# A change to a kernel

A Trainium2 kernel in raw Bass. Each change is traced through the code before it is run; then its result is given, and at the end why.

## The inputs

From the reference program:

~~~python
D_MODEL = 1024
BATCH = 1
SEQ = 1024
DEPTH = 1
PLE_DIM = 256
D_MIX = D_MODEL
GLA_WIDTH = D_MIX // 2
GDN_WIDTH = D_MIX - GLA_WIDTH
GLA_HEADS = 4
GLA_DV = GLA_WIDTH // GLA_HEADS
GLA_DK = GLA_DV // 2
GLA_GATE_RANK = 16
GLA_GATE_NORM = 16.0
GDN_HEADS = 4
GDN_DK = GDN_WIDTH // GDN_HEADS
GDN_DV = GDN_WIDTH // GDN_HEADS
GDN_QKV = 2 * GDN_HEADS * GDN_DK + GDN_HEADS * GDN_DV
CONV_WIDTH = 4
CHUNK = 64
N_EXPERTS = 32
TOP_K = 4
D_FF = D_MODEL
SWIGLU_LIMIT = 7.0
SWIGLU_ALPHA = 1.702
MOE_BLOCK = 128
EPS = 1e-6
IN_SPLITS = (GLA_HEADS * GLA_DK, GLA_HEADS * GLA_DK, GLA_WIDTH, GLA_WIDTH, GLA_GATE_RANK,
             GDN_QKV, GDN_WIDTH, GDN_HEADS, GDN_HEADS)
D_IN = 2 * GLA_HEADS * GLA_DK + 2 * GLA_WIDTH + GLA_GATE_RANK + GDN_QKV + GDN_WIDTH + 2 * GDN_HEADS
kernel_name = 'hybrid_gla_gdn_moe_ple_block'
_drawn_inputs = setup_inputs
def setup_inputs(seed: int = 0) -> dict:
    key = jax.random.key(seed)
    ks = jax.random.split(key, 24)
    f32 = jnp.float32
    def nrm(k, shape, scale):
        return jax.random.normal(k, shape, f32) * scale
    def gain(k, shape):
        return 1.0 + 0.02 * jax.random.normal(k, shape, f32)
    dt = jnp.exp(jax.random.uniform(ks[9], (DEPTH, GDN_HEADS), f32, math.log(1e-3), math.log(1e-1)))
    return {
        'x': nrm(ks[0], (BATCH, SEQ, D_MODEL), 1.0),
        'p': nrm(ks[1], (DEPTH, BATCH, SEQ, PLE_DIM), 1.0),
        'g_mix': gain(ks[2], (DEPTH, D_MODEL)),
        'w_in': nrm(ks[3], (DEPTH, D_MODEL, D_IN), D_MODEL ** -0.5),
        'w_gla_gate': nrm(ks[4], (DEPTH, GLA_GATE_RANK, GLA_HEADS * GLA_DK), GLA_GATE_RANK ** -0.5),
        'b_gla_gate': nrm(ks[5], (DEPTH, GLA_HEADS * GLA_DK), 0.1),
        'g_gla_out': gain(ks[6], (DEPTH, GLA_DV)),
        'w_conv': nrm(ks[7], (DEPTH, CONV_WIDTH, GDN_QKV), CONV_WIDTH ** -0.5),
        'gdn_a_log': jnp.log(jax.random.uniform(ks[8], (DEPTH, GDN_HEADS), f32, 1.0, 16.0)),
        'gdn_dt_bias': dt + jnp.log(-jnp.expm1(-dt)),
        'g_gdn_out': gain(ks[10], (DEPTH, GDN_DV)),
        'w_out': nrm(ks[11], (DEPTH, D_MIX, D_MODEL), D_MIX ** -0.5),
        'g_moe': gain(ks[12], (DEPTH, D_MODEL)),
        'w_router': nrm(ks[13], (DEPTH, D_MODEL, N_EXPERTS), D_MODEL ** -0.5),
        'b_router': nrm(ks[14], (DEPTH, N_EXPERTS), 0.01),
        'w_gate_up': nrm(ks[15], (DEPTH, N_EXPERTS, D_MODEL, 2 * D_FF), D_MODEL ** -0.5),
        'b_gate_up': nrm(ks[16], (DEPTH, N_EXPERTS, 2 * D_FF), 0.01),
        'w_down': nrm(ks[17], (DEPTH, N_EXPERTS, D_FF, D_MODEL), D_FF ** -0.5),
        'b_down': nrm(ks[18], (DEPTH, N_EXPERTS, D_MODEL), 0.01),
        'g_ple_in': gain(ks[19], (DEPTH, D_MODEL)),
        'w_ple_gate': nrm(ks[20], (DEPTH, D_MODEL, D_MODEL), D_MODEL ** -0.5),
        'w_ple_proj': nrm(ks[21], (DEPTH, PLE_DIM, D_MODEL), PLE_DIM ** -0.5),
        'g_ple_post': gain(ks[22], (DEPTH, D_MODEL)),
        'g_final': gain(ks[23], (D_MODEL,)),
    }
def setup_inputs(seed=0):
    import zlib
    import numpy as np
    out = dict(_drawn_inputs(seed))
    spreads = {}
    factors = {'b_gate_up': 8.0,
     'b_down': 8.0,
     'g_ple_in': 21.683,
     'g_ple_post': 21.101,
     'g_final': 8.476}
    for name, (base, spread) in spreads.items():
        noise = np.random.default_rng([zlib.crc32(name.encode()), seed]).standard_normal(out[name].shape)
        drawn = base * np.exp(spread * noise) if base else spread * noise
        out[name] = jnp.asarray(drawn.astype(out[name].dtype))
    for name, factor in factors.items():
        out[name] = (out[name] * factor).astype(out[name].dtype)
    return out
~~~

## The kernel

This version passes the check below. Parts that the changes do not touch are left out, as marked.

~~~python
from contextlib import ExitStack, contextmanager
import numpy as np
import concourse.bass as bass
from concourse import mybir
F32 = mybir.dt.float32
F32R = mybir.dt.float32r
BF16 = mybir.dt.bfloat16
I32 = mybir.dt.int32
U32 = mybir.dt.uint32
ALU = mybir.AluOpType
ACT = mybir.ActivationFunctionType
AX = mybir.AxisListType
P = 128
T, D = 1024, 1024
NT, KT = T // P, D // P
C = 64
# ... lines 17 to 20 left out
E, TOPK, FF = 32, 4, 1024
EPS = 1e-6
HALF = 512
C_GQK, C_GV, C_GR, C_GLR, C_QKV, C_DZ, C_DAB = 0, 512, 1024, 1536, 1552, 3088, 3600
NQKV = 12
TAPS = 4
CAP = 192
ROUNDS = -(-T // CAP)
Y_FIRST, Y_ROUND = (E + 1) * CAP, E * CAP
# ... lines 30 to 42 stand in the diff
    i = np.arange(P)
    same = (i[:, None] // C) == (i[None, :] // C)
    k = np.zeros((P, K_END), np.float32)
# ... lines 46 to 52 left out
    for l in range(LEVELS):
        m = 1 << l
        block = (i[:, None] // (2 * m)) == (i[None, :] // (2 * m))
        k[:, K_LEVEL + l * P:K_LEVEL + (l + 1) * P] = block & (i[:, None] % (2 * m) < m) & (i[None, :] % (2 * m) >= m)
    k[:, K_IOTA:K_IOTA + CAP] = np.arange(CAP)
    for t in range(NT):
# ... lines 59 to 64 stand in the diff
def stage_signals(nc, stage):
    sems = []
    def sem(name):
        sems.append(nc.alloc_semaphore(name=f"{stage}_{name}"))
        return sems[-1]
# ... lines 70 to 75 left out
def keep_running(pe, bank, source, times):
    for _ in range(times):
        pe.matmul(bank, source[:, 0:P], source[:, P:P + HALF], start=True, stop=True)
def project(nc, g, sem):
# ... lines 80 to 86 left out
    with ExitStack() as ph:
        def sb(name, shape, dt=F32):
            return ph.enter_context(nc.sbuf_tensor(name, shape, dt))
# ... lines 90 to 97 left out
        ps = ph.enter_context(nc.psum_tensor("project_psum", [P, 8, HALF], F32))
        x_in, w_raw_in = [sem(f"x_in{i}") for i in range(4)], [sem(f"w_piece{i}") for i in range(2)]
        blank = sem("blank_ready")
        ident_in, consts_in, par_in, gain_in = sem("ident_in"), sem("consts_in"), sem("par_in"), sem("gain_in")
        squared, root_done, rs_done, scaled = (sem(n) for n in ("squared", "root_done", "rs_done", "scaled"))
        turned, n_hi_done, norm_ready, par_turned, par_ready = (sem(n) for n in ("x_turned", "norm_hi", "norm_ready", "par_turned", "par_ready"))
# ... lines 104 to 114 left out
        ident = g.k[:, K_ID:K_ID + P]
# ... lines 116 to 125 left out
        rows = [work[:, i, 0:HALF] for i in range(2)]
# ... lines 127 to 130 left out
        block = ph.enter_context(nc.Block())
# ... lines 132 to 521 left out
    first = {"gqk": C_GQK, "qkv": C_QKV, "gv": C_GV, "gr": C_GR, "dz": C_DZ}
# ... lines 523 to 525 left out
    return np.ascontiguousarray(np.concatenate(cols, axis=1).reshape(KT, P, -1, P).transpose(2, 1, 0, 3).reshape(-1, P, D))
# ... lines 527 to 529 left out
        def sb(name, shape, dt=F32):
            return ph.enter_context(nc.sbuf_tensor(name, shape, dt))
# ... lines 532 to 539 left out
        S = sb("gla_states", [P, 2, NC, P])
# ... lines 541 to 544 left out
        ps = ph.enter_context(nc.psum_tensor("gla_psum", [P, 8, HALF], F32))
# ... lines 546 to 549 left out
        score_done, kept = sem("scores"), sem("scores_kept")
# ... lines 551 to 553 left out
        ident = g.k[:, K_ID:K_ID + P]
        block = ph.enter_context(nc.Block())
# ... lines 556 to 788 left out
        def sb(name, shape, dt=F32):
            return ph.enter_context(nc.sbuf_tensor("dn_" + name, shape, dt))
# ... lines 791 to 796 left out
        cuts = sb("level_masks", [P, 1 + LEVELS, C])
# ... lines 798 to 801 left out
        S = sb("state", [P, 2, G])
        stat = sb("stat", [P, 2, NT, NH])
        first_root = sb("first_root", [P, 1])
        ps = ph.enter_context(nc.psum_tensor("dn_psum", [P, 8, HALF], F32))
        wT = E_
        half_rows = [slice(C * r, C * (r + 1)) for r in range(2)]
        ident, tri = g.k[:, K_ID:K_ID + P], g.k[:, K_TRI:K_TRI + P]
# ... lines 809 to 831 left out
        ROWS, QK, KN, VN, TURN = 0, 3, 4, 5, 6
# ... lines 833 to 838 left out
        block = ph.enter_context(nc.Block())
# ... lines 840 to 1150 left out
def route(nc, g, sem):
    with ExitStack() as ph:
        def sb(name, shape, dt=F32):
            return ph.enter_context(nc.sbuf_tensor("rt_" + name, shape, dt))
        w_out = g.ring_b[:, 1:5].rearrange("p s n -> p (s n)").rearrange("p (k n) -> p k n", k=KT)
        w_router = sb("w_router", [P, KT, E])
        xt = sb("x", [P, 2, D])
        xn = sb("xn", [P, 2, D])
# ... lines 1159 to 1165 stand in the diff
        top_e = sb("top_e", [P, NT, 8], U32)
# ... lines 1167 to 1174 left out
        ps = ph.enter_context(nc.psum_tensor("rt_psum", [P, 8, HALF], F32))
        ident = g.k[:, K_ID:K_ID + P]
        w_out_in = [sem(f"w_out_in{i}") for i in range(KT // 2)]
        w_in_s, bc_in, rows_in = sem("router_in"), sem("broadcasts_in"), sem("bias_rows_in")
        x_in, xn_out = [sem(f"x_in{i}") for i in range(2)], [sem(f"xn_out{i}") for i in range(2)]
        b_turned, b_kept = sem("bias_turned"), sem("bias_kept")
        sums_ready = sem("sums_ready")
        proj, summed, squared, rooted, inv_done, normed = (sem(n) for n in ("projected", "summed", "squared", "rooted", "inverse", "normed"))
        turned, kept, logits, logit_sb, top_done, index_done, index_f, hot_done, chosen_done = (sem(n) for n in (
# ... lines 1184 to 1188 left out
        block = ph.enter_context(nc.Block())
        @block.sync
        def _(sp):
# ... lines 1192 to 1195 left out
            sp.dma_start(w_router[:], g.w_router.rearrange("a (k p) n -> p (a k) n", p=P)).then_inc(w_in_s, 16)
# ... lines 1197 to 1203 stand in the diff
                if t >= 2:
                    sp.wait_ge(summed, t - 1)
                    sp.dma_start(xt[:, t % 2], g.x.rearrange("(t p) d -> t p d", p=P)[t]).then_inc(x_in[t % 2], 16)
                if t >= 1:
# ... lines 1208 to 1213 stand in the diff
            for s in xn_out:
                sp.wait_ge(s, 16 * NT // 2)
        @block.tensor
# ... lines 1217 to 1224 stand in the diff
                    pe.wait_ge(summed, t - 1)
                for k in range(KT):
# ... lines 1227 to 1310 left out
        def _(dve):
# ... lines 1312 to 1346 left out
            def place(t):
# ... lines 1348 to 1350 left out
                dve.scalar_tensor_tensor(out=spot[:], in0=ps[:, 7, 0:E], scalar=1.0, in1=chosen[:, t, :], op0=ALU.add, op1=ALU.mult).then_inc(spot_done, 1)
                dve.wait_ge(spot_done, t + 1)
                dve.tensor_scalar(g.place[:, t, 0:E], spot[:], -1.0, None, ALU.add).then_inc(place_done, 1)
            dve.memset(g.place[:, :, E:E + 1], -1.0).then_inc(list_done, 1)
# ... lines 1355 to 1361 stand in the diff
                    norm(t + 2)
# ... lines 1363 to 1368 left out
            with nc.allow_low_precision(reason="whole numbers below 2**24"):
                dve.tensor_reduce(g.count[:, E:E + 1], ps[:, 7, 0:E], AX.X, ALU.max).then_inc(total_done, 1)
RING_A = 7
def ring_slot(g, i):
    return g.ring_a[:, i] if i < RING_A else g.ring_b[:, i - RING_A]
# ... lines 1374 to 1385 stand in the diff
            return ph.enter_context(nc.sbuf_tensor("ex_" + name, shape, dt))
        self.xT = sb("xT", [P, KT, CAP])
        self.hT = sb("hT", [P, FF // P, CAP])
# ... lines 1389 to 1398 stand in the diff
        self.rank = sb("rank", [P, E])
# ... lines 1400 to 1402 left out
        self.order = sb("order", [P, E + 1], I32)
# ... lines 1404 to 1411 stand in the diff
        self.ps = ph.enter_context(nc.psum_tensor("ex_psum", [P, 8, HALF], F32))
# ... lines 1413 to 1421 stand in the diff
        self.act_step = sem("activation_steps")
# ... lines 1423 to 1432 stand in the diff
        self.share_inv, self.share_done = sem("share_inverse"), sem("shares")
        self.filled = sem("round_rows_filled")
        self.ident = g.k[:, K_ID:K_ID + P]
    def dve_find(self, dve, x, e):
# ... lines 1437 to 1472 stand in the diff
        down = lambda a: a.unsqueeze(1).to_broadcast([P, E, E])
        across = lambda a: a.unsqueeze(2).to_broadcast([P, E, E])
# ... lines 1475 to 1490 left out
        with self.nc.allow_low_precision(reason="whole numbers below 2**24, summed in float32"):
# ... lines 1492 to 1515 left out
    def expert_at(self, eng, n, most=E - 1):
        return eng.value_load(self.order[0:1, bass.ds(n, 1)], min_val=0, max_val=most)
    def dve_slots(self, dve):
# ... lines 1519 to 1529 left out
        with self.nc.allow_low_precision(reason="whole numbers below 2**24, summed in float32"):
            dve.tensor_reduce(g.slot[:].rearrange("p t k -> p (t k)"), self.weigh[:].rearrange("p t k e -> p (t k) e"), AX.X,
                              ALU.add).then_inc(self.slot_done, 1)
# ... lines 1533 to 1564 stand in the diff
            w = ring_slot(self.g, slot).rearrange("p (k n) -> p k n", k=KT)
            pe.wait_ge(self.g.w_in_ring[slot], 16 * m + 16)
            for i in range(2):
                for k in range(KT):
                    mm = pe.matmul(self.ps[:, bank, i * CAP:i * CAP + width], w[:, k, i * P:(i + 1) * P], self.xT[:, k, 0:width],
                                   start=(k == 0), stop=(k == KT - 1))
            mm.then_inc(self.gu_done, 1)
    def dve_gate_up(self, dve, m, e, c):
# ... lines 1573 to 1575 left out
        for i in range(2):
            bias = self.g.b_gu[:, bass.ds(e, 1), 2 * c + i:2 * c + i + 1].rearrange("p a b -> p (a b)")
            dve.tensor_scalar(gate[:, i], self.ps[:, gate_bank, i * CAP:(i + 1) * CAP], bias, 7.0, ALU.add, ALU.min).then_inc(self.gu_kept, 1)
        dve.wait_ge(self.gu_done, 8 * m + 2 * c + 2)
        for i in range(2):
            bias = self.g.b_gu[:, bass.ds(e, 1), 8 + 2 * c + i:8 + 2 * c + i + 1].rearrange("p a b -> p (a b)")
# ... lines 1582 to 1589 left out
        dve.tensor_tensor(self.hT[:, 2 * c:2 * c + 2, :], up, gate, ALU.mult).then_inc(self.h_done, 1)
    def act_sigmoid(self, act, m, c):
        act.wait_ge(self.gu_kept, 16 * m + 4 * c + 2 + 8)
# ... lines 1593 to 1657 stand in the diff
                n_reg = eng.alloc_register("n_" + str(eng.engine).split(".")[-1])
# ... lines 1659 to 1668 left out
                if end is not None:
# ... lines 1670 to 1682 stand in the diff
                    following = x.expert_at(sp, e + 1)
                    for i in range(12):
                        if i < 8:
                            sp.wait_ge(x.gu_done, 8 * e + i + 1)
                        else:
# ... lines 1688 to 1694 stand in the diff
                sp.wait_ge(x.gu_done, 8 * (E - 1) + 6)
# ... lines 1696 to 1701 left out
            sp.wait_ge(x.gu_done, 8 * (E - 1) + 4)
# ... lines 1703 to 1821 stand in the diff
                    x.dve_find(dve, e + 1, x.expert_at(dve, e + 1, E))
                    expert = x.expert_at(dve, e)
# ... lines 1824 to 1842 stand in the diff
                dve.wait_ge(x.shifted, r).then_inc(x.shift_seen, 1)
            overflow(dve, body, shift)
def split_product(pe, out, left_hi, left_lo, right_hi, right_lo, tiles, before=None):
# ... lines 1846 to 1852 left out
def finish(nc, g, sem):
    with ExitStack() as ph:
        def sb(name, shape, dt=F32):
            return ph.enter_context(nc.sbuf_tensor("fi_" + name, shape, dt))
        w_gate, w_proj, post, final = g.ple_weights
        w_hi, w_lo = sb("w_gate_hi", [P, KT, D], F32R), sb("w_gate_lo", [P, KT, D], F32R)
        y = [sb("rows", [P, TOPK, D]), g.ring_a[:, 0:2].rearrange("p s (k n) -> p (s k) n", n=D)]
# ... lines 1860 to 1868 left out
        ps = ph.enter_context(nc.psum_tensor("fi_psum", [P, 8, HALF], F32))
        ident = g.k[:, K_ID:K_ID + P]
# ... lines 1871 to 1875 left out
        mixed, turned, h_hi_done, h_lo_done, gated = (sem(n) for n in ("mixed", "turned", "h_hi", "h_lo", "gate_products"))
# ... lines 1877 to 1880 left out
        block = ph.enter_context(nc.Block())
# ... lines 1882 to 2139 left out
    g.w_gate_up = arrays["w_gate_up"].rearrange("a e k n -> (a e) k n")
    g.w_down = arrays["w_down"].rearrange("a e k n -> (a e) k n")
# ... lines 2142 to 2144 left out
    g.b_gate_up, g.b_down, g.g_ple_in, g.w_ple_gate = arrays["b_gate_up"], arrays["b_down"], arrays["g_ple_in"], arrays["w_ple_gate"]
# ... lines 2146 to 2149 left out
    g.xn_dram = nc.dram_tensor("xn_dram", (T, D), F32).ap()
    g.y_dram = nc.dram_tensor("y_dram", (Y_FIRST + (ROUNDS - 1) * Y_ROUND, D), F32).ap()
    with ExitStack() as ctx:
        def sb(name, shape, dt=F32):
            return ctx.enter_context(nc.sbuf_tensor(name, shape, dt))
        g.k = sb("constants", [P, K_END])
        g.eps = sb("eps", [P, 1])
# ... lines 2157 to 2159 left out
        g.w_in_ring = [ctx.enter_context(nc.semaphore(f"expert_weights_in{i}")) for i in range(12)]
# ... lines 2161 to 2219 left out
~~~

## The check

Each version is built for the chip and then run in the instruction-level simulator with its race detector on. The run must end, and the outputs must be finite and agree with the reference within bounds. A version can fail by a data race, a semaphore race, a deadlock, NaN or inf, wrong values, a read of memory that it has not written, or a refusal by the build. The simulator fills memory that was never written with NaN and refuses most reads of bytes that still belong to an earlier tile.

## Change 1, to the kernel above

~~~diff
--- before.py
+++ after.py
@@ -30,13 +30,20 @@
 PASSES = ((192, 2), (182, 1), (174, 1), (168, 1), (158, 1), (152, 2), (146, 3), (142, 2), (134, 6), (128, 3), (124, 2),
           (120, 2), (116, 2), (112, 2), (108, 2))
 NARROW = sum(ranks for columns, ranks in PASSES if columns > P)
+SQ = 32
+QUARTERS = P // SQ
+PIECE = D // QUARTERS
+BLOCKS, BLOCKS_NARROW = CAP // SQ, P // SQ
 LEVELS = 6
 K_ID, K_TRI, K_CHUNK, K_HALF, K_STRICT, K_ONES, K_LEVEL = 0, 128, 256, 384, 640, 768, 896
 K_IOTA = K_LEVEL + LEVELS * P
 K_TOK = K_IOTA + CAP
 K_E = K_TOK + 2 * NT
 K_SPARE = K_E + E
-K_END = K_SPARE + E
+K_BLOCK = K_SPARE + E
+K_QUARTER = K_BLOCK + P // 32
+K_FOLD = K_QUARTER + 1
+K_END = K_FOLD + P
 R_MIX, R_PLE, R_BG, R_GLA, R_GDN, R_CONV = 0, 8, 16, 18, 19, 20
 R_END = R_CONV + TAPS * NQKV
 def constants():
@@ -59,6 +66,9 @@
         k[:, K_TOK + 2 * t] = t * P
         k[:, K_TOK + 2 * t + 1] = i
     k[:, K_E:K_E + E] = np.arange(E)
+    k[:, K_BLOCK:K_BLOCK + P // 32] = (i[:, None] // 32) == np.arange(P // 32)
+    k[:, K_QUARTER] = i // 32
+    k[:, K_FOLD:K_FOLD + P] = 4.0 * ((i[:, None] % 32) == (i[None, :] % 32))
     k[:, K_SPARE:K_SPARE + E] = np.repeat([CAP - columns for columns, _ in PASSES], [ranks for _, ranks in PASSES])
     return k
 @contextmanager
@@ -1159,7 +1169,8 @@
         xnT = sb("xnT", [P, KT, P])
         gain = sb("g_moe", [P, D])
         b_router = sb("b_router", [P, E])
-        rows = xnT[:, 0:6]
+        rows = xnT[:, 0:4]
+        down_rows = ring_slot(g, 7)[0:E, D:2 * D]
         stat = sb("stat", [P, 3, NT])
         logit = sb("logit", [P, NT, E])
         top, neg, hot = g.top, g.neg, g.hot
@@ -1197,7 +1208,7 @@
             sp.dma_start(gain[:], g.g_moe.rearrange("a d -> (a d)").partition_broadcast(P)).then_inc(bc_in, 16)
             sp.dma_start(b_router[:], g.b_router.rearrange("a d -> (a d)").partition_broadcast(P)).then_inc(bc_in, 16)
             sp.dma_start(rows[:, 0:4], g.b_gate_up.rearrange("a e (j c) -> (a e j) c", c=P).rearrange("(q r) c -> r q c", r=P)).then_inc(rows_in, 16)
-            sp.dma_start(rows[:, 4:6], g.b_down.rearrange("a e (j c) -> (a e j) c", c=P).rearrange("(q r) c -> r q c", r=P)).then_inc(rows_in, 16)
+            sp.dma_start(down_rows, g.b_down.rearrange("a e n -> (a e) n")).then_inc(rows_in, 16)
             for i in range(7):
                 sp.dma_start(ring_slot(g, i).rearrange("p (k n) -> p k n", k=KT), weight_source(g, 0, i)).then_inc(g.w_in_ring[i], 16)
             for t in range(NT):
@@ -1208,6 +1219,7 @@
                     sp.wait_ge(normed, t)
                     sp.dma_start(g.xn_dram.rearrange("(t p) d -> t p d", p=P)[t - 1], xn[:, (t - 1) % 2]).then_inc(xn_out[(t - 1) % 2], 16)
             sp.wait_ge(squared, NT)
+            sp.wait_ge(b_turned, 1)
             sp.dma_start(ring_slot(g, 7).rearrange("p (k n) -> p k n", k=KT), weight_source(g, 0, 7)).then_inc(g.w_in_ring[7], 16)
             sp.wait_ge(normed, NT)
             sp.dma_start(g.xn_dram.rearrange("(t p) d -> t p d", p=P)[NT - 1], xn[:, (NT - 1) % 2]).then_inc(xn_out[(NT - 1) % 2], 16)
@@ -1217,8 +1229,10 @@
         def _(pe):
             def turn_biases():
                 pe.wait_ge(rows_in, 32)
-                for q in range(6):
-                    mm = pe.transpose(ps[:, 6 + q // 4, (q % 4) * P:(q % 4 + 1) * P], rows[:, q], ident)
+                for q in range(4):
+                    pe.transpose(ps[:, 6, q * P:(q + 1) * P], rows[:, q], ident)
+                for j in range(KT):
+                    mm = pe.transpose(ps[:, 7, j * E:(j + 1) * E], down_rows.rearrange("e (c j) -> e j c", j=KT)[:, j], ident[0:E, 0:E])
                 mm.then_inc(b_turned, 1)
             def project_tile(t):
                 if t >= 2:
@@ -1355,7 +1369,7 @@
             norm(0)
             dve.wait_ge(b_turned, 1)
             dve.tensor_copy(g.b_gu[:].rearrange("p e j -> p (e j)"), ps[:, 6, :]).then_inc(b_kept, 1)
-            dve.tensor_copy(g.b_dn[:].rearrange("p e j -> p (e j)"), ps[:, 7, 0:2 * P]).then_inc(b_kept, 1)
+            dve.tensor_copy(g.b_dn[:].rearrange("p e j -> p j e"), ps[:, 7, 0:E * KT].rearrange("p (j e) -> p j e", e=E)).then_inc(b_kept, 1)
             norm(1)
             for t in range(NT):
                 if t + 2 < NT:
@@ -1374,12 +1388,12 @@
 def weight_source(g, e, i):
     if i < 8:
         col = (i % 2) * FF + (i // 2) * 256
-        return g.w_gate_up[e].rearrange("(k p) n -> p k n", p=P)[:, :, col:col + 256]
-    return g.w_down[e].rearrange("(k p) n -> p k n", p=P)[:, :, (i - 8) * 256:(i - 7) * 256]
+        return g.w_gate_up[e].rearrange("(p k) n -> p k n", p=P)[:, :, col:col + 256]
+    return g.w_down[e].rearrange("(k p) n -> p k n", p=P)[:, 2 * (i - 8):2 * (i - 7)]
 class Experts:
     GATE_UP = [(0, 1), (2, 3)]
-    DOWN = (4, 5)
-    TURN, LIST = 6, 7
+    DOWN = [(4, 0), (4, CAP), (5, 0), (5, CAP), (6, 0), (6, CAP), (7, P), (7, P + CAP)]
+    SPARE, LIST = 6, 7
     def __init__(self, nc, g, sem, ph):
         self.nc, self.g = nc, g
         def sb(name, shape, dt=F32):
@@ -1389,10 +1403,8 @@
         self.yT = sb("yT", [P, KT, CAP])
         self.step = sb("step", [P, 2, NT, E])
         self.weigh = sb("weigh", [P, NT, TOPK, E])
-        self.rows_a = sb("rows_a", [P, D])
-        self.rows_b = sb("rows_b", [P, D])
-        self.y_a = sb("y_a", [P, D])
-        self.y_b = sb("y_b", [CAP - P, D])
+        self.rows = sb("rows", [P, BLOCKS, PIECE])
+        self.y = sb("y", [P, BLOCKS, PIECE])
         self.pairs = sb("pairs", [P, E, E])
         self.key = sb("key", [P, E])
         self.tally = sb("tally", [P, E])
@@ -1404,8 +1416,10 @@
         self.sorted_count = sb("sorted_count", [P, E], I32)
         self.mark = sb("mark", [P, NT, CAP], BF16)
         self.token = sb("token", [P, 2 * NT], BF16)
-        self.list_a = sb("list_a", [P, 1], U32)
-        self.list_b = sb("list_b", [CAP - P, 1], U32)
+        self.list = sb("list", [P, BLOCKS], U32)
+        self.fold = sb("fold", [P, P], BF16)
+        self.spread_a = sb("spread_a", [P, 2, BLOCKS_NARROW], BF16)
+        self.spread_b = sb("spread_b", [CAP - P, 2, BLOCKS - BLOCKS_NARROW], BF16)
         self.gate = sb("gate", [P, 2, 2, CAP])
         self.up = sb("up", [P, 2, 2, CAP])
         self.sig = sb("sig", [P, 2, 2, CAP])
@@ -1413,9 +1427,9 @@
         self.marked = sem("marked")
         self.list_summed = sem("list_summed")
         self.listed = sem("listed")
-        self.rows_in = [sem("rows_a_in"), sem("rows_b_in")]
-        self.turned = sem("bank6_filled")
-        self.turn_kept = sem("bank6_emptied")
+        self.spread, self.folded = sem("list_spread"), sem("list_folded")
+        self.rows_in = sem("rows_in")
+        self.x_turned, self.y_turned = sem("x_turned"), sem("y_turned")
         self.gu_done = sem("gate_up_done")
         self.gu_kept = sem("gate_up_kept")
         self.sig_done = sem("sigmoid")
@@ -1423,10 +1437,10 @@
         self.h_done = sem("hT")
         self.dn_done = sem("down_done")
         self.yT_kept = sem("yT_kept")
-        self.y_out = [sem("y_a_out"), sem("y_b_out")]
-        self.ready, self.pad_zero, self.y_b_zero = sem("ready"), sem("rows_b_padding"), sem("y_b_zero")
-        self.rows_free, self.bank6_free, self.pass_stored, self.fill_seen, self.shift_seen = (
-            sem(n) for n in ("gather_rows_free", "bank6_free", "pass_stored", "fill_seen", "shift_seen"))
+        self.y_out = sem("y_out")
+        self.ready, self.y_zero = sem("ready"), sem("y_zero")
+        self.rows_free, self.pass_stored, self.fill_seen, self.shift_seen = (
+            sem(n) for n in ("gather_rows_free", "pass_stored", "fill_seen", "shift_seen"))
         self.shifted = sem("places_shifted")
         self.order_step, self.order_ready = sem("order_steps"), sem("order_ready")
         self.slot_step, self.slot_prod, self.slot_done = sem("slot_steps"), sem("slot_products"), sem("slots")
@@ -1437,36 +1451,53 @@
         dve.wait_ge(self.list_summed, x)
         dve.tensor_tensor(self.mark[:], self.g.k[:, K_IOTA:K_IOTA + CAP].unsqueeze(1).to_broadcast([P, NT, CAP]),
                           self.g.place[:, :, bass.ds(e, 1)].to_broadcast([P, NT, CAP]), ALU.is_equal).then_inc(self.marked, 1)
-    def gather(self, pool, x, fill, narrow=False):
-        pool.wait_ge(self.listed, 2 * x + 2)
-        pool.wait_ge(self.turned, fill).then_inc(self.rows_free, 1)
+    def rows_total(self, x, narrow):
         if narrow:
-            pool.indirect_dma_start(out=self.rows_a[:], out_offset=None, in_=self.g.xn_dram,
-                                    in_offset=bass.IndirectOffsetOnAxis(ap=self.list_a[:, 0:1], axis=0)).then_inc(self.rows_in[0], 16)
-            return
-        for rows, index, n in ((self.rows_a[:], self.list_a, 0), (self.rows_b[0:CAP - P, :], self.list_b, 1)):
-            pool.indirect_dma_start(out=rows, out_offset=None, in_=self.g.xn_dram,
-                                    in_offset=bass.IndirectOffsetOnAxis(ap=index[:, 0:1], axis=0)).then_inc(self.rows_in[n], 16)
-    def pe_list(self, pe, x, narrow=False):
+            return 16 * BLOCKS_NARROW * x + 16 * (BLOCKS_NARROW + NARROW * (BLOCKS - BLOCKS_NARROW))
+        return 16 * BLOCKS * x + 16 * BLOCKS
+    def rows_total_late(self, n):
+        return 16 * BLOCKS * n + self.rows_total(E, True) + 16 * BLOCKS
+    def gather(self, pool, x, narrow=False):
+        pool.wait_ge(self.listed, x + 1)
+        pool.wait_ge(self.x_turned, x).then_inc(self.rows_free, 1)
+        for b in range(BLOCKS_NARROW if narrow else BLOCKS):
+            pool.indirect_dma_start(out=self.rows[:, b, :], out_offset=None, in_=self.g.xn_dram.rearrange("t (a n) -> (t a) n", a=QUARTERS),
+                                    in_offset=bass.IndirectOffsetOnAxis(ap=self.list[:, b:b + 1], axis=0)).then_inc(self.rows_in, 16)
+    def pe_list(self, pe, x, kept, narrow=False):
         pe.wait_ge(self.marked, x + 1)
-        pe.wait_ge(self.listed, 2 * x)
+        pe.wait_ge(self.spread, 2 * x)
+        pe.wait_ge(self.yT_kept, kept)
         for width, lo, at in ((P, 0, 0),) if narrow else ((P, 0, 0), (CAP - P, P, 2)):
             for t in range(NT):
                 mm = pe.matmul(self.ps[0:width, self.LIST, at:at + 2], self.mark[:, t, lo:lo + width],
                                self.token[:, 2 * t:2 * t + 2], start=(t == 0), stop=(t == NT - 1))
         mm.then_inc(self.list_summed, 1)
-    def dve_list(self, dve, x, narrow=False, skipped=0):
+    def dve_spread(self, dve, x, narrow=False):
         dve.wait_ge(self.list_summed, x + 1)
-        dve.wait_ge(self.rows_in[0], 16 * x)
+        dve.wait_ge(self.folded, x)
+        block = self.g.k[:, K_BLOCK:K_BLOCK + BLOCKS_NARROW]
+        dve.tensor_tensor(self.spread_a[:], block.unsqueeze(1).to_broadcast([P, 2, BLOCKS_NARROW]),
+                          self.ps[:, self.LIST, 0:2].unsqueeze(2).to_broadcast([P, 2, BLOCKS_NARROW]), ALU.mult).then_inc(self.spread, 2 if narrow else 1)
         if not narrow:
-            dve.wait_ge(self.rows_in[1], 16 * x - 16 * skipped)
-        if narrow:
-            with self.nc.allow_low_precision(reason="token numbers, summed in float32"):
-                dve.tensor_reduce(self.list_a[:, 0:1], self.ps[:, self.LIST, 0:2], AX.X, ALU.add).then_inc(self.listed, 2)
-            return
-        for width, to, at in ((P, self.list_a, 0), (CAP - P, self.list_b, 2)):
-            with self.nc.allow_low_precision(reason="token numbers, summed in float32"):
-                dve.tensor_reduce(to[0:width, 0:1], self.ps[0:width, self.LIST, at:at + 2], AX.X, ALU.add).then_inc(self.listed, 1)
+            n, more = CAP - P, BLOCKS - BLOCKS_NARROW
+            dve.tensor_tensor(self.spread_b[:], block[0:n, 0:more].unsqueeze(1).to_broadcast([n, 2, more]),
+                              self.ps[0:n, self.LIST, 2:4].unsqueeze(2).to_broadcast([n, 2, more]), ALU.mult).then_inc(self.spread, 1)
+    def pe_fold(self, pe, x, narrow=False):
+        pe.wait_ge(self.spread, 2 * x + 2)
+        pe.wait_ge(self.listed, x)
+        for v in range(2):
+            mm = pe.matmul(self.ps[:, self.LIST, 8:8 + BLOCKS_NARROW], self.fold[:], self.spread_a[:, v], start=(v == 0), stop=(v == 1))
+        for v in range(0 if narrow else 2):
+            mm = pe.matmul(self.ps[:, self.LIST, 8 + BLOCKS_NARROW:8 + BLOCKS], self.fold[0:CAP - P, :], self.spread_b[:, v], start=(v == 0), stop=(v == 1))
+        mm.then_inc(self.folded, 1)
+    def dve_list(self, dve, x, landed, narrow=False):
+        dve.wait_ge(self.folded, x + 1)
+        if landed is not None:
+            dve.wait_ge(self.rows_in, landed)
+        quarter = self.g.k[:, K_QUARTER:K_QUARTER + 1]
+        with self.nc.allow_low_precision(reason="token numbers, summed in float32"):
+            n = BLOCKS_NARROW if narrow else BLOCKS
+            dve.tensor_scalar(self.list[:, 0:n], self.ps[:, self.LIST, 8:8 + n], quarter, None, ALU.add).then_inc(self.listed, 1)
     def dve_order(self, dve):
         g, step = self.g, self.order_step
         numbers, spare_at = g.k[:, K_E:K_E + E], g.k[:, K_SPARE:K_SPARE + E]
@@ -1533,32 +1564,16 @@
         dve.reciprocal(g.neg[:, :, 1:2], g.neg[:, :, 1:2]).then_inc(self.share_inv, 1)
         dve.wait_ge(self.share_inv, 1)
         dve.tensor_tensor(g.share[:], g.top[:, :, 0:TOPK], g.neg[:, :, 1:2].to_broadcast([P, NT, TOPK]), ALU.mult).then_inc(self.share_done, 1)
-    def turned_x(self, q):
-        return self.ps[:, self.TURN, 0:2 * CAP] if q < 3 else self.ps[:, self.LIST, 8:8 + 2 * CAP]
-    def turned_x_pair(self, q):
-        first = (self.TURN, 0) if q < 3 else (self.LIST, 8)
-        return self.ps[:, first[0], first[1]:first[1] + CAP + 2 * P]
-    def pe_turn_x(self, pe, x, fill, q, narrow=False, skipped=0):
-        if q == 0:
-            pe.wait_ge(self.rows_in[0], 16 * x + 16)
-            if not narrow:
-                pe.wait_ge(self.rows_in[1], 16 * x + 16 - 16 * skipped)
-        pe.wait_ge(self.turn_kept, fill + (q if q < 3 else 2))
-        into = self.turned_x(q)
-        for i in range(2):
-            k = 2 * q + i
-            mm = pe.transpose(into[:, i * CAP:i * CAP + P], self.rows_a[:, k * P:(k + 1) * P], self.ident)
-            if not narrow:
-                mm = pe.transpose(self.turned_x_pair(q)[:, i * CAP + P:i * CAP + 2 * P], self.rows_b[:, k * P:(k + 1) * P], self.ident)
-        mm.then_inc(self.turned, 1)
-    def act_keep_x(self, act, x, fill, q, after, width=CAP):
-        act.wait_ge(self.turned, fill + q + 1)
-        act.wait_ge(self.gu_done, after)
-        act.copy(self.xT[:, 2 * q:2 * q + 2, 0:width], self.turned_x(q).rearrange("p (i c) -> p i c", i=2)[:, :, 0:width]).then_inc(self.turn_kept, 1)
-    def pe_gate_up(self, pe, m, fill_x, c, width):
+    def dve_turn_x(self, dve, x, landed, after, narrow=False):
+        n = BLOCKS_NARROW if narrow else BLOCKS
+        dve.wait_ge(self.rows_in, landed)
+        dve.wait_ge(self.gu_done, after)
+        dve.transpose(self.xT[:, :, 0:n * SQ].rearrange("p j (b s) -> p j b s", s=SQ),
+                      self.rows[:, 0:n, :].rearrange("p b (r j) -> p j b r", r=SQ)).then_inc(self.x_turned, 1)
+    def pe_gate_up(self, pe, m, turned, c, width):
         gate_bank, up_bank = self.GATE_UP[c % 2]
         if c == 0:
-            pe.wait_ge(self.turn_kept, fill_x)
+            pe.wait_ge(self.x_turned, turned)
         pe.wait_ge(self.gu_kept, 16 * m + 4 * c + 4)
         for half, bank in ((0, gate_bank), (1, up_bank)):
             slot = 2 * c + half
@@ -1593,65 +1608,49 @@
         act.wait_ge(self.act_step, 8 * m + 2 * c + 2)
         act.activation(self.sig[:, c % 2], self.gate[:, c % 2], ACT.Sigmoid, scale=1.702).then_inc(self.sig_done, 1)
     def pe_down(self, pe, m, c, width):
-        w = ring_slot(self.g, 8 + c).rearrange("p (k n) -> p k n", k=KT)
-        bank = self.DOWN[c % 2]
+        w = ring_slot(self.g, 8 + c).rearrange("p (k q j) -> p k j q", k=2, j=KT)
         pe.wait_ge(self.g.w_in_ring[8 + c], 16 * m + 16)
-        pe.wait_ge(self.yT_kept, 8 * m + 2 * c + 2)
-        for k in range(KT):
-            if c == 0 and k % 2 == 0:
-                pe.wait_ge(self.h_done, 4 * m + k // 2 + 1)
-            for i in range(2):
-                mm = pe.matmul(self.ps[:, bank, i * CAP:i * CAP + width], w[:, k, i * P:(i + 1) * P], self.hT[:, k, 0:width],
-                               start=(k == 0 and i == 0), stop=(k == KT - 1), skip_group_check=True)
+        if c == 0:
+            pe.wait_ge(self.yT_kept, 8 * m + 4)
+            pe.wait_ge(self.listed, m + 2)
+        pe.wait_ge(self.h_done, 4 * m + c + 1)
+        for i in range(2):
+            k = 2 * c + i
+            for j, (bank, first) in enumerate(self.DOWN):
+                mm = pe.matmul(self.ps[:, bank, first:first + width], w[:, i, j], self.hT[:, k, 0:width],
+                               start=(k == 0 and j % 2 == 0), stop=(k == KT - 1), skip_group_check=True)
         mm.then_inc(self.dn_done, 1)
-    def act_down(self, act, m, e, c):
-        act.wait_ge(self.dn_done, 4 * m + c + 1)
-        for i in range(2):
-            bias = self.g.b_dn[:, bass.ds(e, 1), 2 * c + i:2 * c + i + 1].rearrange("p a b -> p (a b)")
-            act.activation(self.yT[:, 2 * c + i, :], self.ps[:, self.DOWN[c % 2], i * CAP:(i + 1) * CAP], ACT.Identity,
-                           bias=bias).then_inc(self.yT_kept, 1)
-    def pe_turn_y(self, pe, fill, kept, q, narrow=False):
-        if narrow and q >= 2:
-            return
-        if q == 0:
-            pe.wait_ge(self.yT_kept, kept)
-        if q < 2:
-            pe.wait_ge(self.turn_kept, fill + q)
-        else:
-            pe.wait_ge(self.turn_kept, fill + q).then_inc(self.bank6_free, 1)
-        tokens = slice(0, P) if q < 2 else slice(P, CAP)
-        n = P if q < 2 else CAP - P
-        for i in range(4):
-            mm = pe.transpose(self.ps[0:n, self.TURN, i * P:(i + 1) * P], self.yT[:, 4 * (q % 2) + i, tokens], self.ident)
-        mm.then_inc(self.turned, 3 if narrow and q == 1 else 1)
-    def dve_keep_y(self, dve, y, fill, q, narrow=False):
-        if narrow and q >= 2:
-            return
-        dve.wait_ge(self.turned, fill + q + 1)
-        n, to = (P, self.y_a) if q < 2 else (CAP - P, self.y_b)
-        dve.wait_ge(self.y_out[q // 2], 16 * y + 16)
-        dve.tensor_copy(to[0:n, (q % 2) * HALF:(q % 2 + 1) * HALF], self.ps[0:n, self.TURN, :]).then_inc(self.turn_kept, 3 if narrow and q == 1 else 1)
-    def store(self, sp, fill, dst_a, dst_b, narrow=False):
-        sp.wait_ge(self.turn_kept, fill + 4)
-        sp.dma_start(dst_a, self.y_a[:]).then_inc(self.y_out[0], 16)
-        if narrow:
-            sp.wait_ge(self.turn_kept, fill + 4).then_inc(self.y_out[1], 16)
-            return
-        sp.dma_start(dst_b, self.y_b[:]).then_inc(self.y_out[1], 16)
-DOWN_THEN_TURNS = ((0, (0,)), (1, (1,)), (2, (2, 3)), (3, ()))
+    def act_down(self, act, m, e):
+        act.wait_ge(self.dn_done, 4 * m + 4)
+        act.wait_ge(self.y_turned, m + 1)
+        for j in (6, 7, 0, 1, 2, 3, 4, 5):
+            bank, first = self.DOWN[j]
+            bias = self.g.b_dn[:, bass.ds(e, 1), j:j + 1].rearrange("p a b -> p (a b)")
+            act.activation(self.yT[:, j, :], self.ps[:, bank, first:first + CAP], ACT.Identity, bias=bias).then_inc(self.yT_kept, 1)
+    def dve_turn_y(self, dve, y, narrow=False):
+        n = BLOCKS_NARROW if narrow else BLOCKS
+        dve.wait_ge(self.yT_kept, 8 * y + 4)
+        dve.wait_ge(self.y_out, 16 * QUARTERS * y + 16)
+        dve.transpose(self.y[:, 0:n, :].rearrange("p b (r j) -> p b j r", r=SQ),
+                      self.yT[:, :, 0:n * SQ].rearrange("p j (b s) -> p b j s", s=SQ)).then_inc(self.y_turned, 1)
+    def store(self, sp, y, region, narrow=False):
+        n = BLOCKS_NARROW if narrow else BLOCKS
+        sp.wait_ge(self.y_turned, y + 1)
+        for a in range(QUARTERS):
+            sp.dma_start(region[0:n * SQ, a * PIECE:(a + 1) * PIECE].rearrange("(b s) r -> s b r", s=SQ),
+                         self.y[a * SQ:(a + 1) * SQ, 0:n, :]).then_inc(self.y_out, 16)
 def experts(nc, g, sem):
     with ExitStack() as ph:
         x = Experts(nc, g, sem, ph)
         block = ph.enter_context(nc.Block())
         def rows(region):
-            part = g.y_dram.rearrange("(r n) d -> r n d", n=CAP)[bass.ds(region, 1)].rearrange("a n d -> (a n) d")
-            return part[0:P, :], part[P:CAP, :]
+            return g.y_dram.rearrange("(r n) d -> r n d", n=CAP)[bass.ds(region, 1)].rearrange("a n d -> (a n) d")
         def load(sp, e, i):
             if i < 8:
-                src = g.w_gate_up[bass.ds(e, 1)].rearrange("a (k p) n -> p (a k) n", p=P)[:, :, (i % 2) * FF + (i // 2) * 256:(i % 2) * FF + (i // 2) * 256 + 256]
+                src = g.w_gate_up[bass.ds(e, 1)].rearrange("a (p k) n -> p (a k) n", p=P)[:, :, (i % 2) * FF + (i // 2) * 256:(i % 2) * FF + (i // 2) * 256 + 256]
             else:
-                src = g.w_down[bass.ds(e, 1)].rearrange("a (k p) n -> p (a k) n", p=P)[:, :, (i - 8) * 256:(i - 7) * 256]
-            sp.dma_start(ring_slot(g, i).rearrange("p (k n) -> p k n", k=KT), src).then_inc(g.w_in_ring[i], 16)
+                src = g.w_down[bass.ds(e, 1)].rearrange("a (k p) n -> p (a k) n", p=P)[:, 2 * (i - 8):2 * (i - 7)]
+            sp.dma_start(ring_slot(g, i).rearrange("p (k n) -> p k n", k=KT if i < 8 else 2), src).then_inc(g.w_in_ring[i], 16)
         def overflow(eng, body, start=None, end=None):
             most = eng.value_load(g.count[0:1, E:E + 1], min_val=0, max_val=T)
             with eng.If(most > CAP):
@@ -1670,13 +1669,13 @@
                     end()
         @block.sync
         def _(sp):
-            for r in x.rows_in:
-                sp.wait_ge(r, 16)
+            sp.wait_ge(x.rows_in, x.rows_total(0, False))
             for i in range(8, 12):
                 load(sp, 0, i)
-            sp.wait_ge(x.y_b_zero, 1)
+            sp.wait_ge(x.y_zero, 1)
             unused = g.y_dram[(NARROW + 1) * CAP:Y_FIRST, :].rearrange("(r n) d -> n r d", n=CAP)[P:CAP]
-            sp.dma_start(unused, x.y_b[:].unsqueeze(1).to_broadcast([CAP - P, E - NARROW, D])).then_inc(x.y_out[1], 16)
+            blank = x.y[0:CAP - P, 0:QUARTERS, :].rearrange("p b r -> p (b r)")
+            sp.dma_start(unused, blank.unsqueeze(1).to_broadcast([CAP - P, E - NARROW, D])).then_inc(x.y_out, 16)
             sp.wait_ge(x.order_ready, 1)
             for first, end in ((0, NARROW + 1), (NARROW + 1, E - 1)):
                 with sp.Fori(first, end) as e:
@@ -1688,7 +1687,7 @@
                             sp.wait_ge(x.dn_done, 4 * e + i - 7)
                         load(sp, following, i)
                         if i == 7:
-                            x.store(sp, 8 * e + 4, *rows(e), narrow=first > NARROW)
+                            x.store(sp, e, rows(e), narrow=first > NARROW)
             def load_embedding():
                 w_gate, w_proj, post, final = g.ple_weights
                 sp.dma_start(w_gate, g.w_ple_gate.rearrange("a (k p) n -> p (a k) n", p=P)).then_inc(g.ple_in, 16)
@@ -1703,119 +1702,101 @@
             with sp.If(most <= CAP):
                 load_embedding()
             for y in range(E - 1, E + 1):
-                x.store(sp, 8 * y + 4, *rows(y), narrow=True)
+                x.store(sp, y, rows(y), narrow=True)
             def body(n, r, e):
                 expert = x.expert_at(sp, e)
                 sp.wait_ge(x.dn_done, 4 * n + 4 * E)
                 for i in range(12):
                     load(sp, expert, i)
-                x.store(sp, 8 * n + 8 * (E + 1) + 4, *rows(r * E + e + 1))
-                sp.wait_ge(x.y_out[0], 16 * n + 16 * (E + 3))
-                sp.wait_ge(x.y_out[1], 16 * n + 16 * (E + 3)).then_inc(x.pass_stored, 1)
+                x.store(sp, n + E + 1, rows(r * E + e + 1))
+                sp.wait_ge(x.y_out, 16 * QUARTERS * n + 16 * QUARTERS * (E + 2) + 16).then_inc(x.pass_stored, 1)
             def fill(r):
                 into = g.y_dram[Y_FIRST:, :].rearrange("(r n p) d -> r p n d", r=ROUNDS - 1, p=P)[bass.ds(r - 1, 1)]
                 sp.dma_start(into.rearrange("a p n d -> (a p) n d"),
-                             x.y_a[:].unsqueeze(1).to_broadcast([P, Y_ROUND // P, D])).then_inc(x.filled, 16)
+                             x.y[:, 0:QUARTERS, :].rearrange("p b r -> p (b r)").unsqueeze(1).to_broadcast([P, Y_ROUND // P, D])).then_inc(x.filled, 16)
                 sp.wait_ge(x.filled, 16 * r).then_inc(x.fill_seen, 1)
             overflow(sp, body, fill, load_embedding)
-            for s in x.y_out:
-                sp.wait_ge(s, 16 * (E + 2))
+            sp.wait_ge(x.y_out, 16 * QUARTERS * (E + 1) + 16)
         @block.gpsimd
         def _(pool):
-            pool.memset(x.rows_b[CAP - P:P, :], 0.0).then_inc(x.pad_zero, 1)
-            pool.memset(x.y_b[:], 0.0).then_inc(x.y_b_zero, 1)
-            x.gather(pool, 0, 0)
+            pool.memset(x.y[:], 0.0).then_inc(x.y_zero, 1)
+            pool.memset(x.yT[:], 0.0).then_inc(x.yT_kept, 4)
+            x.gather(pool, 0)
             with pool.Fori(0, NARROW - 1) as e:
-                x.gather(pool, e + 1, 8 * e + 4)
+                x.gather(pool, e + 1)
             with pool.Fori(NARROW - 1, E) as e:
-                x.gather(pool, e + 1, 8 * e + 4, narrow=True)
+                x.gather(pool, e + 1, narrow=True)
             def body(n, r, e):
-                x.gather(pool, n + E + 1, 8 * n + 8 * (E + 1))
-                pool.wait_ge(x.rows_in[0], 16 * n + 16 * (E + 2))
-                pool.wait_ge(x.rows_in[1], 16 * n + 16 * (NARROW + 1))
+                x.gather(pool, n + E + 1)
+                pool.wait_ge(x.rows_in, x.rows_total_late(n))
             overflow(pool, body)
-            pool.wait_ge(x.rows_in[0], 16 * (E + 1))
-            pool.wait_ge(x.rows_in[1], 16 * NARROW)
+            pool.wait_ge(x.rows_in, x.rows_total(E, True))
         @block.tensor
         def _(pe):
-            keep_running(pe, x.ps[:, x.TURN, :], g.k, 1)
-            pe.wait_ge(x.ready, 1)
-            x.pe_list(pe, 0)
-            pe.wait_ge(x.pad_zero, 1)
-            keep_running(pe, x.ps[:, x.TURN, :], g.k, 5)
-            for q in range(4):
-                x.pe_turn_x(pe, 0, 0, q)
-            def one_pass(e, width, narrow_x, narrow_y):
+            keep_running(pe, x.ps[:, x.SPARE, :], g.k, 1)
+            pe.wait_ge(x.ready, 2)
+            x.pe_list(pe, 0, 4)
+            x.pe_fold(pe, 0)
+            keep_running(pe, x.ps[:, x.SPARE, :], g.k, 8)
+            def one_pass(e, width, narrow_x):
                 for c in range(4):
-                    x.pe_gate_up(pe, e, 8 * e + 4, c, width)
+                    x.pe_gate_up(pe, e, e + 1, c, width)
                     if c == 0:
-                        x.pe_list(pe, e + 1, narrow_x)
-                    x.pe_turn_y(pe, 8 * e + 4, 8 * e + 4, c, narrow_y)
-                for c, turns in DOWN_THEN_TURNS:
+                        x.pe_list(pe, e + 1, 8 * e + 4, narrow_x)
+                    if c == 1:
+                        x.pe_fold(pe, e + 1, narrow_x)
+                for c in range(4):
                     x.pe_down(pe, e, c, width)
-                    for q in turns:
-                        x.pe_turn_x(pe, e + 1, 8 * e + 8, q, narrow_x)
             def passes(first, end, columns):
-                cuts = sorted({first, end} | {c for c in (NARROW - 1, NARROW + 1) if first < c < end})
+                cuts = sorted({first, end} | {c for c in (NARROW - 1,) if first < c < end})
                 for lo, hi in zip(cuts, cuts[1:]):
                     if hi == lo + 1:
-                        one_pass(lo, columns, lo + 1 >= NARROW, lo - 1 >= NARROW)
+                        one_pass(lo, columns, lo + 1 >= NARROW)
                     else:
                         with pe.Fori(lo, hi) as e:
-                            one_pass(e, columns, lo + 1 >= NARROW, lo - 1 >= NARROW)
+                            one_pass(e, columns, lo + 1 >= NARROW)
             first = 0
             for columns, ranks in PASSES:
                 passes(first, first + ranks, columns)
                 first += ranks
-            for q in range(4):
-                x.pe_turn_y(pe, 8 * E + 4, 8 * E + 4, q, narrow=True)
             def body(n, r, e):
-                m, fill = n + E, 8 * n + 8 * (E + 1)
-                x.pe_list(pe, n + E + 1)
-                for q in range(4):
-                    x.pe_turn_x(pe, n + E + 1, fill, q, skipped=E + 1 - NARROW)
+                m = n + E
+                x.pe_list(pe, n + E + 1, 8 * m + 4)
+                x.pe_fold(pe, n + E + 1)
                 for c in range(4):
-                    x.pe_gate_up(pe, m, fill + 4, c, CAP)
+                    x.pe_gate_up(pe, m, n + E + 2, c, CAP)
                 for c in range(4):
                     x.pe_down(pe, m, c, CAP)
-                for q in range(4):
-                    x.pe_turn_y(pe, fill + 4, 8 * m + 8 + 4, q)
             overflow(pe, body)
         @block.scalar
         def _(act):
-            act.copy(x.sig[:, 0, 0, 0:1], g.eps[:, 0:1]).then_inc(x.yT_kept, 4)
-            for q in range(4):
-                x.act_keep_x(act, 0, 0, q, 0)
             act.wait_ge(x.order_ready, 1)
-            for first, end in ((0, NARROW - 1), (NARROW - 1, E)):
-                with act.Fori(first, end) as e:
-                    expert = x.expert_at(act, e)
-                    for c in range(4):
-                        x.act_sigmoid(act, e, c)
-                    for c, turns in DOWN_THEN_TURNS:
-                        x.act_down(act, e, expert, c)
-                        for q in turns:
-                            x.act_keep_x(act, e + 1, 8 * e + 8, q, 8 * e + 8, CAP if first == 0 else P)
+            with act.Fori(0, E) as e:
+                expert = x.expert_at(act, e)
+                for c in range(4):
+                    x.act_sigmoid(act, e, c)
+                x.act_down(act, e, expert)
             def body(n, r, e):
-                m, fill = n + E, 8 * n + 8 * (E + 1)
-                for q in range(4):
-                    x.act_keep_x(act, n + E + 1, fill, q, 8 * m)
+                m = n + E
                 for c in range(4):
                     x.act_sigmoid(act, m, c)
                 expert = x.expert_at(act, e)
-                for c in range(4):
-                    x.act_down(act, m, expert, c)
+                x.act_down(act, m, expert)
             overflow(act, body)
         @block.vector
         def _(dve):
-            dve.memset(x.list_a[:], 0).then_inc(x.act_step, 2)
+            dve.memset(x.list[:], 0).then_inc(x.act_step, 2)
+            dve.tensor_copy(x.fold[:], g.k[:, K_FOLD:K_FOLD + P]).then_inc(x.ready, 1)
             dve.tensor_copy(x.token[:], g.k[:, K_TOK:K_TOK + 2 * NT]).then_inc(x.ready, 1)
             x.dve_find(dve, 0, 0)
-            x.dve_list(dve, 0)
-            dve.memset(x.y_a[:, 0:1], 0.0).then_inc(x.y_out[0], 16)
-            dve.memset(x.ps[:, 0:6, :], 0.0).then_inc(x.gu_kept, 8)
+            x.dve_spread(dve, 0)
+            x.dve_list(dve, 0, None)
+            dve.memset(x.ps[:, x.LIST, P:P + 2 * CAP], 0.0).then_inc(x.gu_kept, 4)
+            dve.memset(x.ps[:, 0:6, :], 0.0).then_inc(x.gu_kept, 4)
+            x.dve_turn_x(dve, 0, x.rows_total(0, False), 0)
             x.dve_order(dve)
-            for first, end in ((0, NARROW - 1), (NARROW - 1, NARROW + 1), (NARROW + 1, E)):
+            for first, end in ((0, NARROW - 1), (NARROW - 1, NARROW), (NARROW, NARROW + 1), (NARROW + 1, E)):
+                narrow = first + 1 >= NARROW
                 if first == NARROW - 1:
                     x.dve_slots(dve)
                 with dve.Fori(first, end) as e:
@@ -1824,19 +1805,23 @@
                     for c in range(4):
                         x.dve_gate_up(dve, e, expert, c)
                         if c == 0:
-                            x.dve_list(dve, e + 1, first + 1 >= NARROW)
-                        x.dve_keep_y(dve, e, 8 * e + 4, c, first - 1 >= NARROW)
-            for q in range(4):
-                x.dve_keep_y(dve, E, 8 * E + 4, q, narrow=True)
+                            x.dve_spread(dve, e + 1, narrow)
+                        if c == 1:
+                            x.dve_list(dve, e + 1, x.rows_total(e, first >= NARROW), narrow)
+                        if c == 2:
+                            x.dve_turn_y(dve, e, first - 1 >= NARROW)
+                    x.dve_turn_x(dve, e + 1, x.rows_total(e + 1, narrow), 8 * e + 8, narrow)
+            x.dve_turn_y(dve, E, narrow=True)
             def body(n, r, e):
-                m, fill = n + E, 8 * n + 8 * (E + 1)
+                m = n + E
                 expert = x.expert_at(dve, e)
                 x.dve_find(dve, n + E + 1, expert)
-                x.dve_list(dve, n + E + 1, skipped=E + 1 - NARROW)
+                x.dve_spread(dve, n + E + 1)
+                x.dve_list(dve, n + E + 1, x.rows_total_late(n) - 16 * BLOCKS)
+                x.dve_turn_x(dve, n + E + 1, x.rows_total_late(n), 8 * m)
                 for c in range(4):
                     x.dve_gate_up(dve, m, expert, c)
-                for q in range(4):
-                    x.dve_keep_y(dve, n + E + 1, fill + 4, q)
+                x.dve_turn_y(dve, n + E + 1)
             def shift(r):
                 dve.wait_ge(x.filled, 16 * r)
                 dve.tensor_scalar(g.place[:], g.place[:], -float(CAP), None, ALU.add).then_inc(x.shifted, 1)
~~~

### Trace

**1. Hunks in order.**
- Constants: `SQ=32`, `QUARTERS=4`, `PIECE=256`, `BLOCKS=6`, `BLOCKS_NARROW=4`; `K_BLOCK`, `K_QUARTER` and `K_FOLD` lengthen `g.k` by 133 columns.
- route: `rows` shrinks to `xnT[:, 0:4]`. `down_rows` lies in slot 7, columns 1024:2048, partitions 0:32. SP gains `wait_ge(b_turned, 1)`. Eight transposes go into bank 7 and `b_dn` gets a strided copy.
- `weight_source`/`load`: gate/up rows become `(p k)`; down slots hold two k blocks of 1024 columns.
- Experts: `DOWN` covers banks 4 to 7, LIST shares bank 7, and `rows`, `y`, `list`, `fold` and `spread_*` replace the old buffers.
- Semaphores: `rows_in`, `x_turned`, `y_turned`, `spread`, `folded`, and a single `y_out`.
- Methods: gather in quarters, spread/fold/list, VectorE transposes for x and y, pe_down with k outermost, act_down at the end of a pass, store as four DMAs.
- Engine bodies are rewritten to suit.

**2. Bias layout.** `down_rows.rearrange("e (c j) -> e j c")[:, j]` transposes to bank 7 with partition c, column e, holding b_down[e, 8c+j]. Eight times 32 is 256 columns. The copy puts it in `b_dn[c, e, j]`. pe_down's stationary `"p (k q j) -> p k j q"` gives output partition q the column 8q+j. Bias and product agree. Could slot 7 be refilled before the transposes? The added `b_turned` wait closes that. The other user of slot 7, behind `squared`, is in left-out lines.

**3. Index arithmetic.** PE sums token parts t*128 and i. `dve_spread` places row i in column i//32; values reach at most 896 or 127, multiples exact in bf16. Fold gives out[p,b] = 4*token[32b + p%32], and `quarter` adds p//32. The gather view `(t a) n` wants 4t+a. `spread_b` uses 64 partitions and block columns 0:2, which are tokens 128 to 191. All indices are at most 4095.

**4. x layout.** `rows[32a+s, b, 8r+j]` holds x column 256a+8r+j = 8(32a+r)+j. A 32×32 block transpose puts it at `xT[32a+r, j, 32b+s]`. The weights use row 8p+k. These match. `yT[32a+r, j, 32b+s]` goes to `y[32a+s, b, 8r+j]`, and the store writes row 32b+s, columns 256a on. Also consistent. The Trainium skill ("VectorE: DVE Perf Modes") describes VectorE's transpose as independent 32×32 blocks, which is exactly what is used.

**5. Gather counts.** NARROW = 2+1+1+1+1+2+3+2+6 = 19. Wide x totals 96x+96; narrow totals 64x+672. At x=19: 19*96+64 = 1888, and 64*19+672 = 1888. In the DVE loop e=18 list waits rows_total(18, wide)=1824 and turn waits 1888; e=19 list waits 1888. Pool gathers 1..18 wide and 19..32 narrow. x=32 gives 2720. Late total is 2816 at n=0. Can the next gather's increments fill an earlier total? Gather x waits `x_turned, x`, so x-1 has landed and been read.

**6. List buffers.** `dve_list(e+1)` overwrites `list` after `rows_in` for e. `spread_*` is overwritten after `folded, x`. `pe_list` waits `spread, 2x`; narrow adds 2 at once and wide adds 1+1, so both come to 2 per x. `mark` rewriting keeps `list_summed, x`.

**7. Bank 7.** Users are PE list/fold, DVE spread/list, PE down and ACT down.
- `pe_list(e+1)` waits yT_kept 8e+4: initial 4 plus 8 per act_down, so all of e-1's reads are over.
- Fold waits for spread.
- pe_down(e) waits `listed, e+2`, exactly the count after `dve_list(e+1)`.
- Is dve_list(0) finished before pe_list(1)? PE gate_up(0) waits `x_turned, 1`, issued after it, and turn_x(0) waited for a gather that needed `listed`.

No two engines meet there. Does `start` harm sums? List starts occur during gate_up, when no down sum is open. Down starts only at k=0 on even j; the odd j finds cleared bits and overwrites. Columns 128:512 avoid 0:14.

**8. Initial contents.** ACT reads all 192 columns even when width is 182 or less. Banks 0:6 and bank 7 columns 128:512 are memset; bank 6 is filled across 512 columns by `keep_running`. All finite. That bank 7 memset follows `folded`, with PE then only in bank 6.

**9. Does the split of `gu_kept` matter?** gate_up(0, c=0) waits 4, now met by the LIST memset alone, while `ps[:, 0:6]` may still be filling. PE also waits `x_turned, 1`, from turn_x(0), issued after the big memset on VectorE. The skill's TensorE page calls VectorE's queue strict FIFO; that fixes order, though it is not a statement about visibility. turn_x also waits for DMA rows. c=1 waits 8, which covers the memset. The c=0 case rests on in-order completion within VectorE, the weakest link found.

**10. y side.** Pool zeroes `y` and `yT`; turn_y(0) waits yT_kept 4 and y_out 16, so the `unused` store has finished reading. turn_y(e) waits 64e+16, meaning stores 0..e-1. act_down(e) waits `y_turned, e+1` before rewriting `yT`. Store e waits y_turned e+1. Final wait 64*33+16 counts 33 stores. Narrow store begins at y=20, rank 19; turn_y narrow begins at 20 too. The body waits 64(n+34)+16 after store n+33, correct.

**11. Cycles.** Pass e: PE gate_up 0, list, gate_up 1, fold; DVE find, c0, spread, c1, list, c2, turn_y, c3, turn_x. turn_y(e) needs act_down(e-1), which needs down(e-1) and y_turned e, both earlier. It needs store(e-1), issued at SP's i=7 in pass e-1. turn_x(e+1) needs gather(e+1), which needs listed e+2 and x_turned e+1, both earlier. gate_up(e+1) needs x_turned e+2. No cycle.

**12. Down weights and xT.** Slot 8+c is read only by pe_down c; SP reloads on dn_done 4e+c+1. hT pair c waits `h_done` 4m+c+1. turn_x(e+1) waits gu_done 8e+8 before rewriting `xT`. Body: turned n+34 equals 33 initial turns plus n+1.

**13. Space and legality.** Experts buffers drop 16384 bytes and gain 12288 plus under 400. The constants add 532 bytes in every phase; those totals cannot be formed. New VectorE PSUM reads have one PSUM input each; no Pool or DMA operand is PSUM. `token` and `fold` are covered by `ready` 2. The transpose patterns have three free dimensions; whether the builder takes them is not shown.

**14. Weighing.** Layouts, counts and bank 7 sharing all close. The riskiest new access is bank 7 shared by list and down; `pe.wait_ge(self.listed, m + 2)` with the `kept` wait closes it. The remaining doubts include step 9's reliance on VectorE order and the constants' extra space. The forecast is a pass.

Verdict before the run: it passes the check (chance of passing: 76 in 100).

### Result

The version passed the check. It also gave the right result on a Trainium2 chip.

## Why change 1 passed

A near version failed with a data race:

~~~text
RaceCondition: Single-core race (core 0)
WRITE(rt_xn) without proper synchronization with prior op READ(rt_xn) which is PE instruction #3887, but this WRITE is only synchronized with PE instructions through #3882.
Prior Instruction I-7524 :  PE Matmult out=[dt.float32@rt_psum_set+3584:[[4096, 128], [1, 32]]] in=[dt.float32@constants_set:[[2069, 32], [1, 32]], dt.float32@rt_xn_set:[[2048, 32], [8, 128]]] start_tensor_calc=True stop_tensor_calc=True is_transpose=True tile_size=(32, 128) tile_position=(0, 0) 
[cut]
~~~

From that version to this one:

~~~diff
--- before.py
+++ after.py
@@ -1171,5 +1171,5 @@
         b_router = sb("b_router", [P, E])
         rows = xnT[:, 0:4]
-        down_rows = xn[0:E, 0]
+        down_rows = ring_slot(g, 7)[0:E, D:2 * D]
         stat = sb("stat", [P, 3, NT])
         logit = sb("logit", [P, NT, E])
@@ -1220,4 +1220,5 @@
                     sp.dma_start(g.xn_dram.rearrange("(t p) d -> t p d", p=P)[t - 1], xn[:, (t - 1) % 2]).then_inc(xn_out[(t - 1) % 2], 16)
             sp.wait_ge(squared, NT)
+            sp.wait_ge(b_turned, 1)
             sp.dma_start(ring_slot(g, 7).rearrange("p (k n) -> p k n", k=KT), weight_source(g, 0, 7)).then_inc(g.w_in_ring[7], 16)
             sp.wait_ge(normed, NT)
@@ -1612,4 +1613,5 @@
         if c == 0:
             pe.wait_ge(self.yT_kept, 8 * m + 4)
+            pe.wait_ge(self.listed, m + 2)
         pe.wait_ge(self.h_done, 4 * m + c + 1)
         for i in range(2):
~~~

The bias rows needed a scratch place that nothing overwrites before PE has transposed them. This version uses `down_rows = ring_slot(g, 7)[0:E, D:2 * D]`. The next printed writer of slot 7 is SP's load of `weight_source(g, 0, 7)`, now behind `sp.wait_ge(b_turned, 1)`. `b_turned` rises on the last transpose, and the Trainium skill (TensorE page) says matmuls complete in program order, so that one wait covers all eight.

The near version had `down_rows = xn[0:E, 0]`. Its message names a PE transpose with a 32-row tile that reads `rt_xn` at step 8. Its output at 3584 = 7 × 512 is the start of bank 7, so this is the `j` = 0 bias transpose. A write of `rt_xn` was ordered with PE only through #3882, short of the reader #3887. The writer is not named. Likely it is VectorE's `norm(0)`, which stands before `dve.wait_ge(b_turned, 1)`; its body is left out.

The deciding rule comes from the message: a write must be ordered after the last read of its bytes. The move takes the rows out of `xn`, and the added wait guards their new place. Slot 7 without that wait: not run. The diff also adds `pe.wait_ge(self.listed, m + 2)` in `pe_down`. That line orders PE's down products in bank 7 after VectorE's list read and does not touch `rt_xn`, so it is not the repair of the reported race. This version without that line: not run.

The trace in hindsight. The forecast was right. Step 2 asked whether slot 7 could be refilled before the transposes and closed that with the `b_turned` wait. Step 14 ranked bank 7 as riskiest and rested on the `listed` wait, which the near version lacked as well. The message shown reports only the bias rows, so it neither confirms nor refutes that ranking.

Recounted: 1888 at x = 19, 2720, 2816, 133 columns, 33 stores.

Step 2 left what `squared` protects to unseen lines. Step 9 leaned on VectorE order for the first gate/up product; the checker accepted that schedule, and the chip's result was right. The result also settles step 13's doubts: the space suffices and the builder takes the transpose patterns.

To carry over. When a change stages DMA rows for PE in a borrowed buffer, list every later writer of those bytes on every engine, and find for each the wait or barrier that orders it after the last PE read. Moving the rows to another buffer calls for the same list again.
